# A change to a kernel

A Trainium2 kernel in Tile. Each change is traced through the code before it is run; then its result is given, and at the end why.

## The inputs

From the reference program:

~~~python
D_MODEL = 2048
BATCH = 1
SEQ = 256
DEPTH = 1
HEAD_DIM = D_MODEL // 16
FOX_HEADS = 6
SWA_HEADS = 6
SWA_KV_HEADS = 2
MEM_HEADS = 4
MEM_LEN = 256
WINDOW = 128
Q_BLOCK = 128
D_FF = 5632
EPS = 1e-6
NEG_INF = -1e30
FOX_W = FOX_HEADS * HEAD_DIM
SWA_Q_W = SWA_HEADS * HEAD_DIM
SWA_KV_W = SWA_KV_HEADS * HEAD_DIM
MEM_W = MEM_HEADS * HEAD_DIM
MIX_WIDTH = FOX_W + SWA_Q_W + MEM_W
IN_SPLITS = [FOX_W, FOX_W, FOX_W, FOX_HEADS, SWA_Q_W, SWA_KV_W, SWA_KV_W, MEM_W]
IN_WIDTH = int(sum(IN_SPLITS))
IN_CUTS = [int(c) for c in np.cumsum(IN_SPLITS)[:-1]]
kernel_name = "hybrid_fox_swa_memory_macaron"
_drawn_inputs = setup_inputs
def setup_inputs(seed: int = 0) -> dict:
    key = jax.random.key(seed)
    ks = jax.random.split(key, 32)
    f32 = jnp.float32
    def w(k, shape, fan_in):
        return jax.random.normal(k, shape, f32) * (fan_in ** -0.5)
    def gain(k, shape):
        return 1.0 + 0.02 * jax.random.normal(k, shape, f32)
    L = DEPTH
    return {
        "x": jax.random.normal(ks[0], (BATCH, SEQ, D_MODEL), f32),
        "mem": jax.random.normal(ks[1], (BATCH, MEM_LEN, D_MODEL), f32),
        "ffn1_norm": gain(ks[2], (L, D_MODEL)),
        "ffn1_gate": w(ks[3], (L, D_MODEL, D_FF), D_MODEL),
        "ffn1_up": w(ks[4], (L, D_MODEL, D_FF), D_MODEL),
        "ffn1_down": w(ks[5], (L, D_FF, D_MODEL), D_FF),
        "mix_norm": gain(ks[6], (L, D_MODEL)),
        "mem_norm": gain(ks[7], (L, D_MODEL)),
        "w_in": w(ks[8], (L, D_MODEL, IN_WIDTH), D_MODEL),
        "forget_bias": jax.random.uniform(ks[9], (L, FOX_HEADS), f32, 1.0, 4.0),
        "w_mem_k": w(ks[10], (L, D_MODEL, MEM_W), D_MODEL),
        "w_mem_v": w(ks[11], (L, D_MODEL, MEM_W), D_MODEL),
        "fox_q_gain": gain(ks[12], (L, HEAD_DIM)),
        "fox_k_gain": gain(ks[13], (L, HEAD_DIM)),
        "swa_q_gain": gain(ks[14], (L, HEAD_DIM)),
        "swa_k_gain": gain(ks[15], (L, HEAD_DIM)),
        "swa_sinks": jax.random.normal(ks[16], (L, SWA_HEADS), f32),
        "mem_q_gain": gain(ks[17], (L, HEAD_DIM)),
        "mem_k_gain": gain(ks[18], (L, HEAD_DIM)),
        "w_out": w(ks[19], (L, MIX_WIDTH, D_MODEL), MIX_WIDTH),
        "ffn2_norm": gain(ks[20], (L, D_MODEL)),
        "ffn2_gate": w(ks[21], (L, D_MODEL, D_FF), D_MODEL),
        "ffn2_up": w(ks[22], (L, D_MODEL, D_FF), D_MODEL),
        "ffn2_down": w(ks[23], (L, D_FF, D_MODEL), D_FF),
    }
def setup_inputs(seed=0):
    import zlib
    import numpy as np
    out = dict(_drawn_inputs(seed))
    spreads = {}
    factors = {'ffn1_norm': 6.214,
     'mix_norm': 6.513,
     'mem_norm': 8.0,
     'fox_q_gain': 8.0,
     'fox_k_gain': 8.0,
     'swa_q_gain': 8.0,
     'swa_k_gain': 8.0,
     'swa_sinks': 103.597,
     'mem_q_gain': 8.0,
     'mem_k_gain': 8.0,
     'ffn2_norm': 7.552}
    for name, (base, spread) in spreads.items():
        noise = np.random.default_rng([zlib.crc32(name.encode()), seed]).standard_normal(out[name].shape)
        drawn = base * np.exp(spread * noise) if base else spread * noise
        out[name] = __import__('jax').numpy.asarray(drawn.astype(out[name].dtype))
    for name, factor in factors.items():
        out[name] = (out[name] * factor).astype(out[name].dtype)
    return out
~~~

## The kernel

This version passes the check below.

~~~python
from contextlib import ExitStack
import concourse.bass as bass
import concourse.tile as tile
from concourse import mybir
from concourse.masks import make_identity
from concourse._compat import with_exitstack
F32 = mybir.dt.float32
F32R = mybir.dt.float32r
I32 = mybir.dt.int32
AF = mybir.ActivationFunctionType
ALU = mybir.AluOpType
AX = mybir.AxisListType
PSUM = bass.MemoryType.PSUM
P = 128
D = 2048
NK = D // P
SEQ = 256
NT = SEQ // P
DFF = 5632
NF = DFF // P
HD = 128
NEG = -1e30
EPS = 1e-6
KB = 2
RSQRT_SEED = float(0x5F3759DF)
FOX_Q, FOX_K, FOX_V, FOX_F = 0, 768, 1536, 2304
SWA_Q, SWA_K, SWA_V, MEM_Q = 2310, 3078, 3334, 3590
class Lanes:
    def __init__(self):
        self.queue, self.free, self.lane, self.done = [], [], [None, None], set()
    def put(self, name, make, needs=()):
        self.queue.append((name, make, needs))
    def run(self, name, gen):
        self.free.append([name, gen, 0])
    def _step(self, item):
        item[2] -= 1
        if item[2] > 0:
            return True
        try:
            item[2] = next(item[1])
            return True
        except StopIteration:
            self.done.add(item[0])
            return False
    def tick(self):
        self.free = [i for i in self.free if self._step(i)]
        started = False
        for n in range(2):
            if self.lane[n] is None and not started:
                for q in self.queue:
                    if all(d in self.done for d in q[2]):
                        self.queue.remove(q)
                        self.lane[n] = [q[0], q[1](f"l{n}"), 0]
                        started = True
                        break
            if self.lane[n] is not None and not self._step(self.lane[n]):
                self.lane[n] = None
    def finish(self, *names):
        while not all(n in self.done for n in names):
            self.tick()
@with_exitstack
def hybrid_layer(ctx, tc, x, mem, ffn1_norm, ffn1_gate, ffn1_up, ffn1_down, mix_norm, mem_norm,
                 w_in, forget_bias, w_mem_k, w_mem_v, fox_q_gain, fox_k_gain, swa_q_gain,
                 swa_k_gain, swa_sinks, mem_q_gain, mem_k_gain, w_out, ffn2_norm, ffn2_gate,
                 ffn2_up, ffn2_down, out):
    nc = tc.nc
    x, mem, out = x[0], mem[0], out[0]
    gate1, up1, down1 = ffn1_gate[0], ffn1_up[0], ffn1_down[0]
    gate2, up2, down2 = ffn2_gate[0], ffn2_up[0], ffn2_down[0]
    w_in, w_mem_k, w_mem_v, w_out = w_in[0], w_mem_k[0], w_mem_v[0], w_out[0]
    cpool = ctx.enter_context(tc.tile_pool(name="const", bufs=1))
    r1 = ctx.enter_context(tc.tile_pool(name="r1", bufs=1))
    wpool = ctx.enter_context(tc.tile_pool(name="w", bufs=2))
    small = ctx.enter_context(tc.tile_pool(name="small", bufs=3))
    shift = ctx.enter_context(tc.tile_pool(name="shift", bufs=1))
    shift.tile([P, 8], F32, name="shift")
    ps = ctx.enter_context(tc.tile_pool(name="ps", bufs=1, space=PSUM))
    dpool = ctx.enter_context(tc.tile_pool(name="scratch", bufs=1, space=bass.MemoryType.DRAM))
    def psum(tag, name):
        return ps.tile([P, 2, 512], F32, tag=tag, bufs=2 if tag == "acc" else 1, name=name)
    lanes = Lanes()
    XLOAD = {}
    opening = ExitStack()
    opening.enter_context(tc.manual_schedule())
    x_sb = cpool.tile([P, NT, D], F32, name="x_sb")
    xv = x.rearrange("(t p) d -> p t d", p=P)
    graw1 = cpool.tile([NK, P], F32, name="graw1")
    def load_x(queue, k0, nk):
        cols = slice(k0 * P, (k0 + nk) * P)
        queue.dma_start(x_sb[:, :, cols], xv[:, :, cols])
    load_x(nc.sync, 0, 2)
    nc.scalar.dma_start(graw1, ffn1_norm[0].rearrange("(k p) -> k p", p=P))
    load_x(nc.scalar, 2, 2)
    first_w = [wpool.tile([P, KB, 512], F32, tag="raw", bufs=4, name=f"first_w{i}") for i in range(2)]
    for k in range(2 * KB):
        nc.sync.dma_start(first_w[k // KB][:, k % KB, :], gate1[k * P:(k + 1) * P, 0:512])
    load_x(nc.sync, 4, 2)
    ident = cpool.tile([P, P], F32, name="ident")
    make_identity(nc, ident)
    ones = cpool.tile([P, P], F32, name="ones")
    nc.gpsimd.memset(ones, 1.0)
    warm = cpool.tile([P, 1], F32, name="warm")
    nc.scalar.activation(warm, ones[:, 0:1], AF.Silu)
    gT = cpool.tile([P, 4 * NK + 6], F32, name="gT")
    idle = psum("l1", "idle")
    for _ in range(10):
        nc.tensor.transpose(idle[:, 0, 0:P], ident, ident)
    gps = psum("l1", "gps1")
    nc.tensor.transpose(gps[:, 0, 0:NK], graw1, ident[0:NK, 0:NK])
    nc.vector.tensor_copy(gT[:, 0:NK], gps[:, 0, 0:NK])
    G_FFN1, G_MIX, G_MEM, G_FFN2, G_HEAD = 0, 16, 32, 48, 64
    NG = 3 * NK + 6
    graw = cpool.tile([NG, P], F32, name="graw")
    bias6 = cpool.tile([P, 6], F32, name="bias6")
    sink6 = cpool.tile([P, 6], F32, name="sink6")
    nsink6 = cpool.tile([P, 6], F32, name="nsink6")
    tri3 = cpool.tile([P, 3 * P], F32, name="tri3")
    tri = tri3[:, 0:P]
    cmask = cpool.tile([P, 3 * P], F32, name="cmask")
    dist = cpool.tile([P, 3 * P], F32, name="dist")
    def constants(tag):
        for i, g in enumerate((mix_norm, mem_norm, ffn2_norm)):
            nc.gpsimd.dma_start(graw[i * NK:(i + 1) * NK, :], g[0].rearrange("(k p) -> k p", p=P))
        for i, g in enumerate((fox_q_gain, fox_k_gain, swa_q_gain, swa_k_gain, mem_q_gain, mem_k_gain)):
            nc.gpsimd.dma_start(graw[3 * NK + i:3 * NK + i + 1, :], g)
        nc.gpsimd.dma_start(bias6, forget_bias.to_broadcast([P, 6]))
        nc.gpsimd.dma_start(sink6, swa_sinks.to_broadcast([P, 6]))
        nc.gpsimd.memset(tri3, 1.0)
        for i in range(2):
            nc.gpsimd.affine_select(out=tri3[:, i * P:(i + 1) * P], in_=tri3[:, i * P:(i + 1) * P],
                                    compare_op=ALU.is_ge, fill=0.0, base=0, pattern=[[1, P]],
                                    channel_multiplier=-1)
        nc.gpsimd.memset(cmask, 0.0)
        for i in (0, 2):
            nc.gpsimd.affine_select(out=cmask[:, i * P:(i + 1) * P], in_=cmask[:, i * P:(i + 1) * P],
                                    compare_op=ALU.is_ge, fill=NEG, base=0, pattern=[[-1, P]],
                                    channel_multiplier=1)
        nc.gpsimd.iota(dist[:, 0:P], pattern=[[-1, P]], base=0, channel_multiplier=1,
                       allow_small_or_imprecise_dtypes=True)
        nc.gpsimd.iota(dist[:, P:3 * P], pattern=[[-1, 2 * P]], base=P, channel_multiplier=1,
                       allow_small_or_imprecise_dtypes=True)
        for i, (base, mult, step) in enumerate(((0, 1, -1), (-1, -1, 1), (0, 1, -1))):
            nc.gpsimd.affine_select(out=dist[:, i * P:(i + 1) * P], in_=dist[:, i * P:(i + 1) * P],
                                    compare_op=ALU.is_ge, fill=1e33, base=base, pattern=[[step, P]],
                                    channel_multiplier=mult)
        yield 4
        gp = psum(tag, "gps")
        nc.tensor.transpose(gp[:, 0, 0:NG], graw, ident[0:NG, 0:NG])
        yield 1
        nc.vector.tensor_copy(gT[:, NK:NK + NG], gp[:, 0, 0:NG])
        for i in (0, 2, 4):
            nc.vector.tensor_scalar(out=gT[:, 64 + i:65 + i], in0=gT[:, 64 + i:65 + i],
                                    scalar1=float(HD) ** -0.5, scalar2=None, op0=ALU.mult)
        tc.keep_in_program_order(
            nc.vector.tensor_scalar(out=nsink6, in0=sink6, scalar1=-1.0, scalar2=None, op0=ALU.mult))
    def rsqrt(ss, n, inv, name):
        v = small.tile([P, 16], F32, tag="rs_v", name=f"v_{name}")[:, :n]
        t = small.tile([P, 16], I32, tag="rs_t", name=f"t_{name}")[:, :n]
        y = small.tile([P, 16], I32, tag="rs_y", name=f"y_{name}")[:, :n]
        nc.vector.tensor_scalar(out=v, in0=ss, scalar1=inv, scalar2=EPS, op0=ALU.mult, op1=ALU.add)
        nc.vector.tensor_scalar(out=t, in0=v.bitcast(I32), scalar1=1, scalar2=None,
                                op0=ALU.logical_shift_right)
        nc.vector.tensor_scalar(out=y, in0=t, scalar1=-1.0, scalar2=RSQRT_SEED, op0=ALU.mult, op1=ALU.add)
        nc.vector.tensor_scalar(out=v, in0=v, scalar1=-0.5, scalar2=None, op0=ALU.mult)
        yf, tf = y.bitcast(F32), t.bitcast(F32)
        for _ in range(3):
            nc.vector.tensor_tensor(out=tf, in0=yf, in1=yf, op=ALU.mult)
            nc.vector.tensor_tensor(out=tf, in0=tf, in1=v, op=ALU.mult)
            nc.vector.scalar_tensor_tensor(out=yf, in0=tf, scalar=1.5, in1=yf, op0=ALU.add, op1=ALU.mult)
        return yf
    def load_w(w, k0, nk, c0, width, name):
        raw = wpool.tile([P, KB, 512], F32, tag="raw", bufs=4, name=f"raw_{name}")
        hi = wpool.tile([P, KB, 512], F32R, tag="hi", bufs=3, name=f"hi_{name}")
        lo = wpool.tile([P, KB, 512], F32R, tag="lo", bufs=3, name=f"lo_{name}")
        r, h, l = (t[:, :nk, :width] for t in (raw, hi, lo))
        nc.sync.dma_start(
            r, w[k0 * P:(k0 + nk) * P, c0:c0 + width].rearrange("(k p) c -> p k c", p=P))
        nc.scalar.copy(h, r)
        nc.vector.tensor_tensor(out=l, in0=r, in1=h.bitcast(F32), op=ALU.subtract)
        return h, l
    def split(dst_hi, dst_lo, src):
        nc.scalar.copy(dst_hi, src)
        nc.vector.tensor_tensor(out=dst_lo, in0=src, in1=dst_hi.bitcast(F32), op=ALU.subtract)
    def transpose_chunk(xT, src, k0, nk, g0, name, pause=1, hi_dve=False, tag2=None):
        def stages(tag):
            sv, dst = src(), xT()
            tp = psum(tag, f"tp_{name}").rearrange("p a b -> p (a b)").rearrange("p (k s) -> p k s", k=4)
            tv = [tp[:, k, :] for k in range(4)]
            if tag2 and nk > 1:
                tp2 = psum(tag2, f"tq_{name}")
                tp2 = tp2.rearrange("p a b -> p (a b)").rearrange("p (k s) -> p k s", k=4)
                tv = [(tp2 if k % 2 else tp)[:, k // 2, :] for k in range(4)]
            for k in range(nk):
                for t in range(NT):
                    nc.tensor.transpose(tv[k][:, t * P:(t + 1) * P], sv[:, t, k * P:(k + 1) * P], ident)
            if pause:
                yield pause
            for k in range(nk):
                g = gT[:, g0 + k0 + k:g0 + k0 + k + 1]
                if hi_dve:
                    nc.vector.tensor_scalar(out=dst[:, k0 + k, 0, :], in0=tv[k], scalar1=g, scalar2=None,
                                            op0=ALU.mult)
                else:
                    nc.scalar.activation(dst[:, k0 + k, 0, :], tv[k], AF.Copy, scale=g)
                nc.vector.scalar_tensor_tensor(out=dst[:, k0 + k, 1, :], in0=tv[k], scalar=g,
                                               in1=dst[:, k0 + k, 0, :].bitcast(F32), op0=ALU.mult,
                                               op1=ALU.subtract)
            yield 1
        return stages
    def quad_transposes(dst, src):
        sv = src.rearrange("p t (k b s) -> p b t k s", b=4, s=32)
        dv = dst.rearrange("p k (t a s) -> p a t k s", t=NT, s=32)
        for a in range(4):
            for b in range(4):
                tc.keep_in_program_order(
                    nc.vector.transpose(out=dv[32 * b:32 * b + 32, a], in_=sv[32 * a:32 * a + 32, b]))
                if b % 2:
                    yield 1
    def square_sums(ss, src, c):
        for t in range(NT):
            junk = small.tile([P, 512], F32, tag="junk", bufs=2, name="junk")
            tc.keep_in_program_order(
                nc.scalar.activation(junk, src[:, t, :], AF.Square, accum_out=ss[:, t, c:c + 1]))
    def row_rstd(ss, name):
        tot = small.tile([P, NT], F32, tag="rowtot", name=f"tot_{name}")
        nc.vector.tensor_reduce(out=tot, in_=ss, axis=AX.X, op=ALU.add)
        return rsqrt(tot, NT, 1.0 / D, name)
    def mm_rows(acc, aT, kt, wh, wl, first, last):
        w = wh.shape[-1]
        for t in range(NT):
            hi, lo = aT[:, kt, 0, t * P:(t + 1) * P], aT[:, kt, 1, t * P:(t + 1) * P]
            nc.tensor.matmul(acc[:, t, :w], hi, wh, start=first, stop=False)
            nc.tensor.matmul(acc[:, t, :w], hi, wl, start=False, stop=False)
            nc.tensor.matmul(acc[:, t, :w], lo, wh, start=False, stop=last)
    def project(acc, aT, w, c0, width, kts, nk_all, done, name, before=None):
        for k0, n in kts:
            k = k0
            while k < k0 + n:
                b = min(KB, k0 + n - k)
                if before:
                    before(k)
                wh, wl = load_w(w, k, b, c0, width, f"{name}_{k}")
                for j in range(b):
                    mm_rows(acc, aT, k + j, wh[:, j, :], wl[:, j, :], done == 0, done == nk_all - 1)
                    done += 1
                k += b
                lanes.tick()
        return done
    def project_end(acc, aT, w, c0, k0, n, name, landed):
        tiles = []
        for k in range(k0, k0 + n, KB):
            wh, wl = load_w(w, k, KB, c0, 512, f"{name}_{k}")
            tiles += [(wh[:, j, :], wl[:, j, :]) for j in range(KB)]
        for t in range(NT):
            for j, (wh, wl) in enumerate(tiles):
                hi, lo = (aT[:, k0 + j, i, t * P:(t + 1) * P] for i in range(2))
                nc.tensor.matmul(acc[:, t, :], hi, wh, start=False, stop=False)
                nc.tensor.matmul(acc[:, t, :], hi, wl, start=False, stop=False)
                nc.tensor.matmul(acc[:, t, :], lo, wh, start=False, stop=j == n - 1)
            for c, width in ((0, 256), (256, 256)) if t else ((0, 512),):
                landed(t, c, width)
        lanes.tick()
    def project_first(acc, aT, w, x_tiles, ordered, name):
        pairs = [[wpool.tile([P, KB, 512], F32R, tag=tag, bufs=3, name=f"{tag}_{name}_{2 * i}")
                  for tag in ("hi", "lo")] for i in range(2)]
        def split_one(k):
            h, l = (t[:, k % KB, :] for t in pairs[k // KB])
            split(h, l, first_w[k // KB][:, k % KB, :])
            return h, l
        def batch(k):
            if k in XLOAD:
                load_x(nc.sync, *XLOAD[k])
            return load_w(w, k, KB, 0, 512, f"{name}_{k}")
        x_tiles(0)
        wh, wl = split_one(0)
        x_tiles(1)
        for a, v in ((0, wh), (1, wh), (0, wl)):
            for t in range(NT):
                nc.tensor.matmul(acc[:, t, :], aT[:, 0, a, t * P:(t + 1) * P], v, start=a == 0 and v is wh,
                                 stop=False)
        one = split_one(1)
        x_tiles(2)
        mm_rows(acc, aT, 1, *one, False, False)
        lanes.tick()
        two, three = split_one(2), split_one(3)
        mm_rows(acc, aT, 2, *two, False, False)
        nxt = batch(4)
        x_tiles(4)
        mm_rows(acc, aT, 3, *three, False, False)
        lanes.tick()
        for k in range(4, NK, KB):
            (wh, wl), nxt = nxt, batch(k + KB) if k + KB < NK else None
            if k == 6:
                ordered()
            x_tiles(k + KB)
            for j in range(KB):
                mm_rows(acc, aT, k + j, wh[:, j, :], wl[:, j, :], False, k + j == NK - 1)
            lanes.tick()
    def ffn(xT, before, first, stats, wg, wu, wd, after, last, name):
        with tc.tile_pool(name=f"h_{name}", bufs=1, reuse_waits="tile") as hpool, \
                tc.tile_pool(name=f"ht_{name}", bufs=2, reuse_waits="tile") as htmp:
            hT = hpool.tile([P, NF, 2, SEQ], F32R, name=f"hT_{name}")
            def transpose_h(j, h):
                raw = htmp.tile([P, 4, SEQ], F32, tag="raw", bufs=1, name=f"hr_{name}{j}")
                yield from quad_transposes(raw, h)
                for b in range(2):
                    f = slice(4 * j + 2 * b, 4 * j + 2 * b + 2)
                    split(hT[:, f, 0, :], hT[:, f, 1, :], raw[:, 2 * b:2 * b + 2, :])
                    yield 1
            rstd = None
            for j in range(DFF // 512):
                acc = psum("acc", f"g{name}{j}")
                if j == 0 and first:
                    project_first(acc, xT, wg, *first, f"{name}g{j}")
                else:
                    project(acc, xT, wg, j * 512, 512, [(0, NK)], NK, 0, f"{name}g{j}",
                            None if j else before)
                if j == 0:
                    rstd = stats()
                g = htmp.tile([P, NT, 512], F32, tag="g", bufs=2, name=f"gs{name}{j}")
                for t in range(NT):
                    nc.scalar.activation(g[:, t, :], acc[:, t, :], AF.Silu, scale=rstd[:, t:t + 1])
                acc = psum("acc", f"u{name}{j}")
                project(acc, xT, wu, j * 512, 512, [(0, NK)], NK, 0, f"{name}u{j}")
                for t in range(NT):
                    nc.vector.scalar_tensor_tensor(out=g[:, t, :], in0=acc[:, t, :],
                                                   scalar=rstd[:, t:t + 1], in1=g[:, t, :],
                                                   op0=ALU.mult, op1=ALU.mult)
                lanes.run(f"hT{name}{j}", transpose_h(j, g))
            def before_d(k):
                if k >= NF - 4:
                    lanes.finish(f"hT{name}{DFF // 512 - 1}")
            for c in range(4):
                acc = psum("acc", f"d{name}{c}")
                def landed(t, c0, width):
                    xc = x_sb[:, t, c * 512 + c0:c * 512 + c0 + width]
                    nc.vector.scalar_tensor_tensor(out=xc, in0=acc[:, t, c0:c0 + width], scalar=0.5, in1=xc,
                                                   op0=ALU.mult, op1=ALU.add)
                    after(c, t, c0, width)
                ending = 2 if last and c == 3 else 0
                project(acc, hT, wd, c * 512, 512, [(0, NF - ending)], NF, 0, f"{name}d{c}",
                        None if c else before_d)
                if ending:
                    project_end(acc, hT, wd, c * 512, NF - ending, ending, f"{name}d{c}", landed)
                else:
                    for t in range(NT):
                        landed(t, 0, 512)
    def xchunk(c):
        return x_sb[:, :, c * 512:(c + 1) * 512]
    ss0 = cpool.tile([P, NT, 4], F32, name="ss0")
    ss1 = cpool.tile([P, NT, 4], F32, name="ss1")
    ssm = cpool.tile([P, NT, 4], F32, name="ssm")
    ss2 = cpool.tile([P, NT, 4], F32, name="ss2")
    x0T = r1.tile([P, NK, 2, SEQ], F32R, tag="r1", name="x0T")
    XLOAD.update({6: (6, 2), 8: (8, 4), 10: (12, 4)})
    XTRANS = {0: (0, 1), 1: (1, 1), 2: (2, 2), 4: (4, 2), 6: (6, 2), 8: (8, 4), 12: (12, 4)}
    def x_tiles(k):
        if k in XTRANS:
            k0, nk = XTRANS[k]
            cut = x_sb[:, :, k0 * P:(k0 + nk) * P]
            tags = ("l1", "l0") if k0 == 1 else ("l0", "l1")
            for _ in transpose_chunk(lambda: x0T, lambda: cut, k0, nk, G_FFN1, f"x0_{k0}", 0, k0 == 0,
                                     tags[1])(tags[0]):
                pass
    def sum_stages(ss, src, c, wait=None):
        yield 2 + c if wait is None else wait
        square_sums(ss, src(c), c)
    def after_x0T():
        yield 7
    for c in range(4):
        lanes.run(f"ss0_{c}", sum_stages(ss0, xchunk, c, 4 + c))
    lanes.run("x0T", after_x0T())
    lanes.put("consts", constants, ("x0T",))
    memv = mem.rearrange("(t p) d -> p t d", p=P)
    memTs = []
    def mem_raw(c):
        raw = wpool.tile([P, NT, 512], F32, tag="raw", bufs=4, name=f"mraw{c}")
        nc.sync.dma_start(raw, memv[:, :, c * 512:(c + 1) * 512])
        return raw
    def mem_stages_T(c):
        def stages(tag):
            raw = mem_raw(c)
            yield 3
            yield from transpose_chunk(lambda: memTs[0], lambda: raw, 4 * c, 4, G_MEM, f"mem{c}")(tag)
            square_sums(ssm, raw, c)
        return stages
    def after1(c, t, c0, width):
        if t == 0:
            return
        if c == 0:
            memTs.append(r1.tile([P, NK, 2, SEQ], F32R, tag="r1", name="memT"))
        if c < 2:
            for i in (2 * c, 2 * c + 1):
                lanes.put(f"memT{i}", mem_stages_T(i), ("consts",))
        square_sums(ss1, xchunk(c), c)
    def stats0():
        lanes.finish(*(f"ss0_{c}" for c in range(4)))
        return row_rstd(ss0, "x0")
    ffn(x0T, None, (x_tiles, opening.close), stats0, gate1, up1, down1, after1, False, "a")
    memT = memTs[0]
    lanes.finish("memT3")
    with tc.tile_pool(name="mix", bufs=1, reuse_waits="tile") as mx, \
            tc.tile_pool(name="mixt", bufs=2, reuse_waits="tile") as mt:
        rm = row_rstd(ssm, "mem")
        def heads_T(acc, nh, r, gi, dst, name, off=0):
            q = mt.tile([P, NT, 512], F32, tag="q", name=f"q_{name}")
            s = small.tile([P, NT, 4], F32, tag="hs", name=f"hs_{name}")
            cols = lambda h: slice(off + h * HD, off + (h + 1) * HD)
            nc.vector.memset(s, 1.0)
            for t in range(NT):
                for h in range(nh):
                    junk = small.tile([P, HD], F32, tag="junkh", bufs=2, name="junkh")
                    nc.scalar.activation(junk, acc[:, t, cols(h)], AF.Square, scale=r[:, t:t + 1],
                                         accum_out=s[:, t, h:h + 1])
                yield 1
            rq = rsqrt(s.rearrange("p t h -> p (t h)"), NT * 4, 1.0 / HD, name)
            rq = rq.rearrange("p (t h) -> p t h", t=NT)
            nc.vector.tensor_tensor(out=rq, in0=rq, in1=r[:, :, None].to_broadcast([P, NT, 4]),
                                    op=ALU.mult)
            yield 2
            for t in range(NT):
                for h in range(nh):
                    nc.scalar.activation(q[:, t, h * HD:(h + 1) * HD], acc[:, t, cols(h)], AF.Copy,
                                         scale=rq[:, t, h:h + 1])
            yield 2
            tv = acc.rearrange("p a b -> p (a b)")[:, :nh * SEQ].rearrange("p (h s) -> p h s", h=nh)
            for h in range(nh):
                for t in range(NT):
                    nc.tensor.transpose(tv[:, h, t * P:(t + 1) * P], q[:, t, h * HD:(h + 1) * HD], ident)
            yield 1
            nc.scalar.activation(dst, tv, AF.Copy, scale=gT[:, G_HEAD + gi:G_HEAD + gi + 1])
        mkT = mx.tile([P, 4, SEQ], F32, name="mkT")
        mv = mx.tile([P, NT, 512], F32, name="mv")
        x1T = mx.tile([P, NK, 2, SEQ], F32R, name="x1T")
        for c in range(4):
            lanes.put(f"x1T{c}", transpose_chunk(lambda: x1T, lambda c=c: xchunk(c), 4 * c, 4, G_MIX,
                                                 f"x1_{c}"))
        r1s = row_rstd(ss1, "x1")
        acc = psum("acc", "mk")
        project(acc, memT, w_mem_k, 0, 512, [(0, NK)], NK, 0, "mk")
        lanes.run("mk", heads_T(acc, 4, rm, 5, mkT, "mk"))
        acc = psum("acc", "mv")
        project(acc, memT, w_mem_v, 0, 512, [(0, NK)], NK, 0, "mv")
        lanes.finish("x1T3", "mk")
        qkv = r1.tile([P, 32 * SEQ], F32, tag="r1", name="qkv")
        slots = qkv.rearrange("p (n s) -> p n s", s=SEQ)
        mqT, fqT, fkT = slots[:, 0:4, :], slots[:, 4:10, :], slots[:, 10:16, :]
        sqT, skT = slots[:, 16:22, :], slots[:, 22:24, :]
        fv = slots[:, 24:30, :].rearrange("p n s -> p (n s)").rearrange("p (t w) -> p t w", t=NT)
        sv = slots[:, 30:32, :]
        mixT = mx.tile([P, 16, 2, SEQ], F32R, name="mixT")
        z = mx.tile([P, NT, 6], F32, name="z")
        lf = mx.tile([P, NT, 6], F32, name="lf")
        cq = mx.tile([P, NT, 6], F32, name="cq")
        nck_all = mx.tile([P, 6, 3 * P], F32, name="nck_all")
        nck = nck_all[0:6, 0, :]
        nck_dram = dpool.tile([6, 3 * P], F32, name="nck_dram")
        def rows(acc, r, dst, c0=0):
            for t in range(NT):
                w = dst.shape[-1]
                nc.scalar.activation(dst[:, t, :], acc[:, t, c0:c0 + w], AF.Copy, scale=r[:, t:t + 1])
            yield 1
        def chunk(c0, width, name):
            acc = psum("acc", name)
            project(acc, x1T, w_in, c0, width, [(0, NK)], NK, 0, name)
            return acc
        def put_heads(h0, po):
            split(mixT[:, h0:h0 + 2, 0, :], mixT[:, h0:h0 + 2, 1, :], po[:, :, 0:SEQ])
        def normalise(p, sm, segs, name):
            ri = small.tile([P, NT, 2], F32, tag="ri", name=f"ri_{name}")
            nc.vector.reciprocal(out=ri, in_=sm)
            for i in range(2):
                for t in range(NT):
                    nc.vector.tensor_scalar(out=p[:, i, segs[t]], in0=p[:, i, segs[t]],
                                            scalar1=ri[:, t, i:i + 1], scalar2=None, op0=ALU.mult)
        def add_mask():
            yield 6
            for h in range(6):
                nc.vector.tensor_tensor(out=nck_all[:, h, :], in0=nck_all[:, h, :], in1=cmask, op=ALU.add)
                yield 1
        def forget(tag):
            nc.vector.scalar_tensor_tensor(out=lf, in0=z, scalar=-1.0, in1=z, op0=ALU.mult, op1=ALU.min)
            nc.scalar.activation(lf, lf, AF.Exp)
            nc.scalar.activation(lf, lf, AF.Ln, bias=1.0)
            nc.vector.scalar_tensor_tensor(out=lf, in0=z, scalar=0.0, in1=lf, op0=ALU.min, op1=ALU.subtract)
            yield 3
            cp = psum(tag, "cps")
            nc.tensor.matmul(cp[:, 0, 0:6], tri, lf[:, 0, :], start=True, stop=True)
            nc.tensor.matmul(cp[:, 0, 8:14], ones, lf[:, 0, :], start=True, stop=False)
            nc.tensor.matmul(cp[:, 0, 8:14], tri, lf[:, 1, :], start=False, stop=True)
            nc.tensor.matmul(cp[0:6, 1, 0:3 * P], lf[:, 0, :], tri3, start=True, stop=False)
            nc.tensor.matmul(cp[0:6, 1, 2 * P:3 * P], lf[:, 1, :], tri, start=False, stop=True)
            yield 1
            for t in range(NT):
                nc.vector.tensor_copy(cq[:, t, :], cp[:, 0, 8 * t:8 * t + 6])
            nc.vector.tensor_scalar(out=nck, in0=cp[0:6, 1, 0:3 * P], scalar1=-1.0, scalar2=None,
                                    op0=ALU.mult)
            nc.gpsimd.dma_start(nck_dram, nck)
            nc.gpsimd.dma_start(nck_all.rearrange("p h s -> p (h s)"),
                              nck_dram.rearrange("h s -> (h s)")[None, :].to_broadcast([P, 6 * 3 * P]))
            lanes.run("mask", add_mask())
        SEG = (slice(0, P), slice(P, 3 * P))
        def logits(tag, h0, qT, kT, fox, name):
            sp = psum(tag, f"s_{name}")
            for i in range(2):
                q, k = qT(h0 + i), kT(h0 + i)
                for t, keys in enumerate((k[:, 0:P], k)):
                    nc.tensor.matmul(sp[:, i, SEG[t]], q[:, t * P:(t + 1) * P], keys, start=True, stop=True)
            if fox:
                s = mx.tile([P, 2, 3 * P], F32, name=f"ss_{name}")
            else:
                s = mt.tile([P, 2, 512], F32, tag="s", name=f"ss_{name}")[:, :, 0:3 * P]
            nm = small.tile([P, NT, 2], F32, tag="nm", name=f"nm_{name}")
            sm = small.tile([P, NT, 2], F32, tag="sm", name=f"sm_{name}")
            yield 3
            for i in range(2):
                if fox:
                    for t in range(NT):
                        nc.vector.scalar_tensor_tensor(
                            out=s[:, i, SEG[t]], in0=sp[:, i, SEG[t]], scalar=cq[:, t, h0 + i:h0 + i + 1],
                            in1=nck_all[:, h0 + i, SEG[t]], op0=ALU.add, op1=ALU.add)
                else:
                    slope = 2.0 ** (-8.0 * (h0 + i + 1) / 6)
                    nc.vector.scalar_tensor_tensor(out=s[:, i, :], in0=dist, scalar=-slope,
                                                   in1=sp[:, i, 0:3 * P], op0=ALU.mult, op1=ALU.add)
            for t in range(NT):
                nc.vector.tensor_reduce(out=nm[:, t, :], in_=s[:, :, SEG[t]], axis=AX.X, op=ALU.max,
                                        negate=True)
            if not fox:
                nc.vector.tensor_tensor(out=nm, in0=nm,
                                        in1=nsink6[:, None, h0:h0 + 2].to_broadcast([P, NT, 2]),
                                        op=ALU.min)
            yield 3
            if not fox:
                es = small.tile([P, NT, 2], F32, tag="es", name=f"es_{name}")
                nc.vector.tensor_tensor(out=es, in0=nm,
                                        in1=sink6[:, None, h0:h0 + 2].to_broadcast([P, NT, 2]),
                                        op=ALU.add)
                nc.scalar.activation(es, es, AF.Exp)
            for i in range(2):
                for t in range(NT):
                    nc.scalar.activation(s[:, i, SEG[t]], s[:, i, SEG[t]], AF.Exp,
                                         bias=nm[:, t, i:i + 1], accum_out=sm[:, t, i:i + 1])
            yield 3
            if not fox:
                nc.vector.tensor_tensor(out=sm, in0=sm, in1=es, op=ALU.add)
            normalise(s, sm, SEG, name)
            yield 1
            pp = psum(tag, f"pt_{name}")
            for i in range(2):
                for j in range(3):
                    nc.tensor.transpose(pp[:, i, j * P:(j + 1) * P], s[:, i, j * P:(j + 1) * P], ident)
            yield 1
            pTs[name] = s
            nc.scalar.copy(s, pp[:, :, 0:3 * P])
            yield 1
        pTs = {}
        def values(tag, h0, v, mix0, name):
            po = psum(tag, f"o_{name}")
            pT = pTs[name]
            for i in range(2):
                v0, v1 = v(h0 + i)
                nc.tensor.matmul(po[:, i, 0:SEQ], v0, pT[:, i, 0:SEQ], start=True, stop=False)
                nc.tensor.matmul(po[:, i, P:SEQ], v1, pT[:, i, SEQ:3 * P], start=False, stop=True)
            yield 2
            put_heads(mix0 + h0, po)
        def fox_logits(h0):
            return lambda tag: logits(tag, h0, lambda h: fqT[:, h, :], lambda h: fkT[:, h, :], True,
                                      f"f{h0}")
        def fox_values(h0):
            return lambda tag: values(tag, h0, lambda h: (fv[:, 0, h * HD:(h + 1) * HD],
                                                          fv[:, 1, h * HD:(h + 1) * HD]), 0, f"f{h0}")
        def swa_pair(h0):
            def v(h):
                g = h // 3
                return sv[:, 0, g * HD:(g + 1) * HD], sv[:, 1, g * HD:(g + 1) * HD]
            def stages(tag):
                yield from logits(tag, h0, lambda h: sqT[:, h, :], lambda h: skT[:, h // 3, :], False,
                                  f"w{h0}")
                yield from values(tag, h0, v, 6, f"w{h0}")
            return stages
        def mem_pair(h0):
            return lambda tag: mem_stages(tag, h0)
        def mem_stages(tag, h0):
            name = f"m{h0}"
            sp = psum(tag, f"s_{name}")
            for i in range(2):
                for t in range(NT):
                    nc.tensor.matmul(sp[:, i, t * SEQ:(t + 1) * SEQ], mqT[:, h0 + i, t * P:(t + 1) * P],
                                     mkT[:, h0 + i, :], start=True, stop=True)
            nm = small.tile([P, 2, NT], F32, tag="nmm", name=f"nm_{name}")
            yield 2
            nc.vector.tensor_reduce(out=nm, in_=sp.rearrange("p i (t s) -> p i t s", t=NT), axis=AX.X,
                                    op=ALU.max, negate=True)
            s = mt.tile([P, 2, 512], F32, tag="s", name=f"ss_{name}")
            sm = small.tile([P, NT, 2], F32, tag="sm", name=f"sm_{name}")
            segs = [slice(t * SEQ, (t + 1) * SEQ) for t in range(NT)]
            yield 1
            for i in range(2):
                for t in range(NT):
                    nc.scalar.activation(s[:, i, segs[t]], sp[:, i, segs[t]], AF.Exp,
                                         bias=nm[:, i, t:t + 1], accum_out=sm[:, t, i:i + 1])
            yield 1
            normalise(s, sm, segs, name)
            yield 3
            pp = psum(tag, f"pt_{name}")
            for i in range(2):
                for t in range(NT):
                    for k in range(2):
                        nc.tensor.transpose(pp[:, i, k * SEQ + t * P:k * SEQ + (t + 1) * P],
                                            s[:, i, t * SEQ + k * P:t * SEQ + (k + 1) * P], ident)
            yield 2
            pT = s
            nc.scalar.copy(pT, pp)
            yield 1
            po = psum(tag, f"o_{name}")
            for i in range(2):
                for k in range(2):
                    nc.tensor.matmul(po[:, i, 0:SEQ], mv[:, k, (h0 + i) * HD:(h0 + i + 1) * HD],
                                     pT[:, i, k * SEQ:(k + 1) * SEQ], start=k == 0, stop=k == 1)
            yield 1
            put_heads(12 + h0, po)
        lanes.run("mv", rows(acc, rm, mv))
        acc = chunk(MEM_Q, 512, "mq")
        lanes.run("mq", heads_T(acc, 4, r1s, 4, mqT, "mq"))
        for h in (0, 2):
            lanes.put(f"m{h}", mem_pair(h), ("mk", "mv", "mq"))
        acc = chunk(FOX_F, 390, "sqa")
        for t in range(NT):
            nc.vector.scalar_tensor_tensor(out=z[:, t, :], in0=acc[:, t, 0:6], scalar=r1s[:, t:t + 1],
                                           in1=bias6, op0=ALU.mult, op1=ALU.add)
        lanes.run("sqa", heads_T(acc, 3, r1s, 2, sqT[:, 0:3, :], "sqa", 6))
        lanes.put("forget", forget)
        acc = chunk(SWA_K, 512, "skv")
        lanes.run("sv", rows(acc, r1s, sv, 256))
        lanes.run("sk", heads_T(acc, 2, r1s, 3, skT, "sk"))
        lanes.put("w0", swa_pair(0), ("sqa", "sk", "sv"))
        acc = chunk(SWA_Q + 384, 384, "sqb")
        lanes.run("sqb", heads_T(acc, 3, r1s, 2, sqT[:, 3:6, :], "sqb"))
        for h in (2, 4):
            lanes.put(f"w{h}", swa_pair(h), ("sqa", "sqb", "sk", "sv"))
        for half, (a, b) in (("a", (0, 3)), ("b", (3, 6))):
            for g, (c0, dst) in enumerate(((FOX_Q, fqT), (FOX_K, fkT))):
                name = f"f{'qk'[g]}{half}"
                acc = chunk(c0 + a * HD, 384, name)
                lanes.run(name, heads_T(acc, 3, r1s, g, dst[:, a:b, :], name))
            if half == "a":
                lanes.put("f0", fox_logits(0), ("mask", "fqa", "fka"))
            else:
                for h in (2, 4):
                    lanes.put(f"f{h}", fox_logits(h), ("mask", "fqa", "fka", "fqb", "fkb"))
        for half, a in (("a", 0), ("b", 384)):
            acc = chunk(FOX_V + a, 384, f"fv{half}")
            lanes.run(f"fv{half}", rows(acc, r1s, fv[:, :, a:a + 384]))
            if half == "a":
                lanes.put("v0", fox_values(0), ("f0", "fva"))
            else:
                for h in (2, 4):
                    lanes.put(f"v{h}", fox_values(h), (f"f{h}", "fva", "fvb"))
        lanes.finish("w0", "w2", "w4", "m0", "m2")
        early, late = [(6, 10)], [(0, 6)]
        accs, done = [], []
        for c in range(2):
            accs.append(psum("acc", f"wo{c}"))
            done.append(project(accs[c], mixT, w_out, c * 512, 512, early, 16, 0, f"wo{c}e"))
        lanes.finish("v0", "v2", "v4")
        x2T = r1.tile([P, NK, 2, SEQ], F32R, tag="r1", name="x2T")
        for c in range(4):
            if c < 2:
                acc = accs[c]
                project(acc, mixT, w_out, c * 512, 512, late, 16, done[c], f"wo{c}l")
            else:
                acc = psum("acc", f"wo{c}")
                project(acc, mixT, w_out, c * 512, 512, [(0, 16)], 16, 0, f"wo{c}")
            xc = xchunk(c)
            nc.vector.tensor_tensor(out=xc, in0=acc, in1=xc, op=ALU.add)
            lanes.put(f"bT{c}", transpose_chunk(lambda: x2T, lambda c=c: xchunk(c), 4 * c, 4, G_FFN2,
                                                f"x2_{c}"))
            lanes.run(f"ss2_{c}", sum_stages(ss2, xchunk, c, 3))
        lanes.finish("bT2")
    ov = out.rearrange("(t p) d -> p t d", p=P)
    def store(c, t, c0, width):
        cols = slice(c * 512 + c0, c * 512 + c0 + width)
        (nc.sync, nc.scalar)[t ^ (c0 > 0)].dma_start(ov[:, t, cols], x_sb[:, t, cols])
    def stats2():
        lanes.finish("ss2_3")
        return row_rstd(ss2, "x2")
    ffn(x2T, lambda k: lanes.finish("bT3") if k == 12 else None, None, stats2, gate2, up2, down2, store, True, "b")
_INS = ["x", "mem", "ffn1_norm", "ffn1_gate", "ffn1_up", "ffn1_down", "mix_norm", "mem_norm", "w_in",
        "forget_bias", "w_mem_k", "w_mem_v", "fox_q_gain", "fox_k_gain", "swa_q_gain", "swa_k_gain",
        "swa_sinks", "mem_q_gain", "mem_k_gain", "w_out", "ffn2_norm", "ffn2_gate", "ffn2_up",
        "ffn2_down"]
_OUTS = [((1, 256, 2048), "float32")]
def kernel(**inputs):
    import numpy as _np
    import concourse.bacc as _bacc
    import concourse.tile as _tile
    from concourse import mybir as _mybir
    from concourse.bass_utils import run_bass_kernel_spmd as _run
    nc = _bacc.Bacc("TRN2", target_bir_lowering=False, num_devices=1)
    arrays, args = {}, []
    for name in _INS:
        a = _np.ascontiguousarray(inputs[name])
        arrays[f"in_{name}_dram"] = a
        args.append(nc.dram_tensor(f"in_{name}_dram", a.shape, _mybir.dt.from_np(a.dtype), kind="ExternalInput").ap())
    for i, (shape, dtype) in enumerate(_OUTS):
        dt = _mybir.dt.from_np(_np.dtype(dtype))
        args.append(nc.dram_tensor(f"out_{i}_dram", shape, dt, kind="ExternalOutput").ap())
    with _tile.TileContext(nc) as tc:
        hybrid_layer(tc, *args)
    r = _run(nc, [arrays], core_ids=[0])
    got = tuple(r.results[0][f"out_{i}_dram"] for i in range(len(_OUTS)))
    return got[0]
~~~

## The check

Each version is built for the chip and then run in the instruction-level simulator with its race detector on. The run must end, and the outputs must be finite and agree with the reference within bounds. A version can fail by a data race, a semaphore race, a deadlock, NaN or inf, wrong values, a read of memory that it has not written, or a refusal by the build. The simulator fills memory that was never written with NaN and refuses most reads of bytes that still belong to an earlier tile. Tile gives a tile its slot at its first write; tiles of one tag take their slots in the order in which the code first writes them, while other ready work may be reordered; a deadlock over slots is found when the kernel is built.

## Change 1, to the kernel above

~~~diff
--- before.py
+++ after.py
@@ -207,15 +207,34 @@
                                                op1=ALU.subtract)
             yield 1
         return stages
-    def quad_transposes(dst, src):
-        sv = src.rearrange("p t (k b s) -> p b t k s", b=4, s=32)
-        dv = dst.rearrange("p k (t a s) -> p a t k s", t=NT, s=32)
+    def turn(dst, tmp, src, name):
+        for t in range(NT):
+            tc.keep_in_program_order(
+                nc.vector.transpose(
+                    out=tmp.rearrange("p (t b k s) -> p t k b s", b=4, t=NT, s=32)[:, t],
+                    in_=src[:, t, :].rearrange("p (k b f) -> p k b f", b=4, f=32)))
+        yield 2
+        far = dpool.tile([NT, 4, 32, 4, P], F32, tag="far", bufs=2, name=f"far_{name}")
         for a in range(4):
-            for b in range(4):
-                tc.keep_in_program_order(
-                    nc.vector.transpose(out=dv[32 * b:32 * b + 32, a], in_=sv[32 * a:32 * a + 32, b]))
-                if b % 2:
-                    yield 1
+            nc.sync.dma_start(far[:, :, :, a, :].rearrange("t b f n -> f (t b) n"),
+                              tmp[32 * a:32 * a + 32, :].rearrange("f (c n) -> f c n", n=P))
+        yield 2
+        nc.sync.dma_start(dst.rearrange("p (t n) -> p t n", t=NT), far.rearrange("t b f a n -> (b f) t (a n)"))
+        yield 3
+    def turned(dst):
+        return dst.rearrange("p (c k s) -> p k c s", c=4 * NT, s=32)
+    def turn_chunk(xT, src, tiles, k0, g0, name):
+        sv, dst, (tmp, raw) = src(), xT(), tiles()
+        yield from turn(raw, tmp, sv, name)
+        rv = turned(raw)
+        for k in range(4):
+            g = gT[:, g0 + k0 + k:g0 + k0 + k + 1]
+            hi, lo = (dst[:, k0 + k, i, :].rearrange("p (c s) -> p c s", s=32) for i in range(2))
+            nc.scalar.activation(hi, rv[:, k], AF.Copy, scale=g)
+            nc.vector.scalar_tensor_tensor(out=lo, in0=rv[:, k], scalar=g, in1=hi.bitcast(F32), op0=ALU.mult,
+                                           op1=ALU.subtract)
+            if k % 2:
+                yield 1
     def square_sums(ss, src, c):
         for t in range(NT):
             junk = small.tile([P, 512], F32, tag="junk", bufs=2, name="junk")
@@ -296,16 +315,20 @@
             for j in range(KB):
                 mm_rows(acc, aT, k + j, wh[:, j, :], wl[:, j, :], False, k + j == NK - 1)
             lanes.tick()
-    def ffn(xT, before, first, stats, wg, wu, wd, after, last, name):
+    def ffn(xT, before, first, stats, wg, wu, wd, after, beside, last, name):
         with tc.tile_pool(name=f"h_{name}", bufs=1, reuse_waits="tile") as hpool, \
                 tc.tile_pool(name=f"ht_{name}", bufs=2, reuse_waits="tile") as htmp:
             hT = hpool.tile([P, NF, 2, SEQ], F32R, name=f"hT_{name}")
+            def turn_tiles(n):
+                return [htmp.tile([P, 4 * SEQ], F32, tag=f"turn{i}", bufs=1, name=f"turn{i}_{n}")
+                        for i in range(2)]
             def transpose_h(j, h):
-                raw = htmp.tile([P, 4, SEQ], F32, tag="raw", bufs=1, name=f"hr_{name}{j}")
-                yield from quad_transposes(raw, h)
-                for b in range(2):
-                    f = slice(4 * j + 2 * b, 4 * j + 2 * b + 2)
-                    split(hT[:, f, 0, :], hT[:, f, 1, :], raw[:, 2 * b:2 * b + 2, :])
+                tmp, raw = turn_tiles(f"h{name}{j}")
+                yield from turn(raw, tmp, h, f"h{name}{j}")
+                for b in (0, 2):
+                    f = slice(4 * j + b, 4 * j + b + 2)
+                    split(*(hT[:, f, i, :].rearrange("p k (c s) -> p k c s", s=32) for i in range(2)),
+                          turned(raw)[:, b:b + 2])
                     yield 1
             rstd = None
             for j in range(DFF // 512):
@@ -345,6 +368,10 @@
                 else:
                     for t in range(NT):
                         landed(t, 0, 512)
+                if beside and c == 0:
+                    beside(htmp, turn_tiles)
+            if beside:
+                lanes.finish("memT")
     def xchunk(c):
         return x_sb[:, :, c * 512:(c + 1) * 512]
     ss0 = cpool.tile([P, NT, 4], F32, name="ss0")
@@ -373,32 +400,26 @@
     lanes.put("consts", constants, ("x0T",))
     memv = mem.rearrange("(t p) d -> p t d", p=P)
     memTs = []
-    def mem_raw(c):
-        raw = wpool.tile([P, NT, 512], F32, tag="raw", bufs=4, name=f"mraw{c}")
-        nc.sync.dma_start(raw, memv[:, :, c * 512:(c + 1) * 512])
-        return raw
-    def mem_stages_T(c):
-        def stages(tag):
-            raw = mem_raw(c)
-            yield 3
-            yield from transpose_chunk(lambda: memTs[0], lambda: raw, 4 * c, 4, G_MEM, f"mem{c}")(tag)
+    def mem_stages_T(htmp, turn_tiles):
+        for c in range(4):
+            raw = htmp.tile([P, NT, 512], F32, tag="g", bufs=2, name=f"mraw{c}")
+            nc.sync.dma_start(raw, memv[:, :, c * 512:(c + 1) * 512])
+            yield 4
+            yield from turn_chunk(lambda: memTs[0], lambda: raw, lambda: turn_tiles(f"m{c}"), 4 * c, G_MEM, f"m{c}")
             square_sums(ssm, raw, c)
-        return stages
+            yield 1
+    def mem_turns(htmp, turn_tiles):
+        lanes.finish("consts")
+        memTs.append(r1.tile([P, NK, 2, SEQ], F32R, tag="r1", name="memT"))
+        lanes.run("memT", mem_stages_T(htmp, turn_tiles))
     def after1(c, t, c0, width):
-        if t == 0:
-            return
-        if c == 0:
-            memTs.append(r1.tile([P, NK, 2, SEQ], F32R, tag="r1", name="memT"))
-        if c < 2:
-            for i in (2 * c, 2 * c + 1):
-                lanes.put(f"memT{i}", mem_stages_T(i), ("consts",))
-        square_sums(ss1, xchunk(c), c)
+        if t == NT - 1:
+            square_sums(ss1, xchunk(c), c)
     def stats0():
         lanes.finish(*(f"ss0_{c}" for c in range(4)))
         return row_rstd(ss0, "x0")
-    ffn(x0T, None, (x_tiles, opening.close), stats0, gate1, up1, down1, after1, False, "a")
+    ffn(x0T, None, (x_tiles, opening.close), stats0, gate1, up1, down1, after1, mem_turns, False, "a")
     memT = memTs[0]
-    lanes.finish("memT3")
     with tc.tile_pool(name="mix", bufs=1, reuse_waits="tile") as mx, \
             tc.tile_pool(name="mixt", bufs=2, reuse_waits="tile") as mt:
         rm = row_rstd(ssm, "mem")
@@ -432,16 +453,21 @@
         mkT = mx.tile([P, 4, SEQ], F32, name="mkT")
         mv = mx.tile([P, NT, 512], F32, name="mv")
         x1T = mx.tile([P, NK, 2, SEQ], F32R, name="x1T")
-        for c in range(4):
-            lanes.put(f"x1T{c}", transpose_chunk(lambda: x1T, lambda c=c: xchunk(c), 4 * c, 4, G_MIX,
-                                                 f"x1_{c}"))
+        def tiles(n):
+            return [mt.tile([P, 4 * SEQ], F32, tag="s", name=f"turn{i}_{n}") for i in range(2)]
+        def turn_x(xT, name, g0, c):
+            return turn_chunk(lambda: xT, lambda: xchunk(c), lambda: tiles(f"{name}{c}"), 4 * c, g0, f"{name}{c}")
+        def turns_x1():
+            for c in range(4):
+                yield from turn_x(x1T, "x1", G_MIX, c)
+        lanes.run("x1T", turns_x1())
         r1s = row_rstd(ss1, "x1")
         acc = psum("acc", "mk")
         project(acc, memT, w_mem_k, 0, 512, [(0, NK)], NK, 0, "mk")
         lanes.run("mk", heads_T(acc, 4, rm, 5, mkT, "mk"))
         acc = psum("acc", "mv")
         project(acc, memT, w_mem_v, 0, 512, [(0, NK)], NK, 0, "mv")
-        lanes.finish("x1T3", "mk")
+        lanes.finish("mk")
         qkv = r1.tile([P, 32 * SEQ], F32, tag="r1", name="qkv")
         slots = qkv.rearrange("p (n s) -> p n s", s=SEQ)
         mqT, fqT, fkT = slots[:, 0:4, :], slots[:, 4:10, :], slots[:, 10:16, :]
@@ -462,7 +488,8 @@
             yield 1
         def chunk(c0, width, name):
             acc = psum("acc", name)
-            project(acc, x1T, w_in, c0, width, [(0, NK)], NK, 0, name)
+            project(acc, x1T, w_in, c0, width, [(0, NK)], NK, 0, name,
+                    lambda k: k == 12 and lanes.finish("x1T"))
             return acc
         def put_heads(h0, po):
             split(mixT[:, h0:h0 + 2, 0, :], mixT[:, h0:h0 + 2, 1, :], po[:, :, 0:SEQ])
@@ -509,7 +536,8 @@
             if fox:
                 s = mx.tile([P, 2, 3 * P], F32, name=f"ss_{name}")
             else:
-                s = mt.tile([P, 2, 512], F32, tag="s", name=f"ss_{name}")[:, :, 0:3 * P]
+                s = mt.tile([P, 4 * SEQ], F32, tag="s", name=f"ss_{name}")
+                s = s.rearrange("p (i s) -> p i s", i=2)[:, :, 0:3 * P]
             nm = small.tile([P, NT, 2], F32, tag="nm", name=f"nm_{name}")
             sm = small.tile([P, NT, 2], F32, tag="sm", name=f"sm_{name}")
             yield 3
@@ -592,7 +620,7 @@
             yield 2
             nc.vector.tensor_reduce(out=nm, in_=sp.rearrange("p i (t s) -> p i t s", t=NT), axis=AX.X,
                                     op=ALU.max, negate=True)
-            s = mt.tile([P, 2, 512], F32, tag="s", name=f"ss_{name}")
+            s = mt.tile([P, 4 * SEQ], F32, tag="s", name=f"ss_{name}").rearrange("p (i s) -> p i s", i=2)
             sm = small.tile([P, NT, 2], F32, tag="sm", name=f"sm_{name}")
             segs = [slice(t * SEQ, (t + 1) * SEQ) for t in range(NT)]
             yield 1
@@ -674,10 +702,12 @@
                 project(acc, mixT, w_out, c * 512, 512, [(0, 16)], 16, 0, f"wo{c}")
             xc = xchunk(c)
             nc.vector.tensor_tensor(out=xc, in0=acc, in1=xc, op=ALU.add)
-            lanes.put(f"bT{c}", transpose_chunk(lambda: x2T, lambda c=c: xchunk(c), 4 * c, 4, G_FFN2,
-                                                f"x2_{c}"))
+            if c < 3:
+                lanes.run(f"bT{c}", turn_x(x2T, "x2", G_FFN2, c))
+            else:
+                lanes.put(f"bT{c}", transpose_chunk(lambda: x2T, lambda: xchunk(3), 12, 4, G_FFN2, "x2_3"))
             lanes.run(f"ss2_{c}", sum_stages(ss2, xchunk, c, 3))
-        lanes.finish("bT2")
+        lanes.finish("bT0", "bT1", "bT2")
     ov = out.rearrange("(t p) d -> p t d", p=P)
     def store(c, t, c0, width):
         cols = slice(c * 512 + c0, c * 512 + c0 + width)
@@ -685,7 +715,7 @@
     def stats2():
         lanes.finish("ss2_3")
         return row_rstd(ss2, "x2")
-    ffn(x2T, lambda k: lanes.finish("bT3") if k == 12 else None, None, stats2, gate2, up2, down2, store, True, "b")
+    ffn(x2T, lambda k: lanes.finish("bT3") if k == 12 else None, None, stats2, gate2, up2, down2, store, None, True, "b")
 _INS = ["x", "mem", "ffn1_norm", "ffn1_gate", "ffn1_up", "ffn1_down", "mix_norm", "mem_norm", "w_in",
         "forget_bias", "w_mem_k", "w_mem_v", "fox_q_gain", "fox_k_gain", "swa_q_gain", "swa_k_gain",
         "swa_sinks", "mem_q_gain", "mem_k_gain", "w_out", "ffn2_norm", "ffn2_gate", "ffn2_up",
~~~

### Trace

1. Inventory, in diff order.
 - `quad_transposes` is replaced by `turn`: two 128-partition VectorE transposes, four DMAs into DRAM tile `far` (tag `far`, bufs=2), one DMA back. `turned` and `turn_chunk` are new.
 - `ffn` gains `beside`; htmp tag `raw` becomes `turn0` and `turn1` (4096 B each, bufs=1). `transpose_h` splits through `turned`.
 - After down column 0, `beside` runs; `lanes.finish("memT")` comes at the end of the pool.
 - Mem chunks now land in htmp tag `g` rather than wpool `raw`; one generator `memT` replaces four queue items.
 - `x1T` is built by one free generator using mt tag `s` (bufs=2). `lanes.finish("x1T3", "mk")` becomes `lanes.finish("mk")`; `chunk` gets a `before` that finishes `x1T` at k == 12.
 - The `s` tiles become `[P, 4 * SEQ]` with a view.
 - `bT0` to `bT2` become free generators; `bT3` stays a PSUM chunk. The finish names all three.

2. Does `turn` place the elements rightly? Each 32x32 block is transposed within its own partitions, as the Trainium skill says of the VectorE transpose (a 4x4 grid of independent blocks). So `tmp[32a+f, (t b k s)] = src[32a+s, t, (k b f)]`. The store gives `far[t,b,f,a,(k s)]`, with (t b) merging at strides 65536 = 4 x 16384. The load gives `raw[(b f), t, (a k s)]`. `turned` reads c = (t a), so the token is 32c+s = 128t+32a+s, and the partition is the feature within chunk k. The mapping is right.

3. Shapes and engines: the transposes are SBUF to SBUF with three free dims, the innermost 32. The DMAs step partitions in dim 0 only: `tmp[32 * a:32 * a + 32, :]` is [32, 8, 128], and the load destination is [128, 2, 512]. Legal. The load follows the four stores through the tracked tile `far`, so their order does not rest on the shared queue; Tile places the waits.

4. Space in the ffn, per partition: const with x_sb 16384 + 7200, r1 32768, w 40960, small 6368, shift 32, giving 103712. hT is 44 x 2 x 256 x 4 = 90112. htmp is g 8192 + turn 8192 = 16384. Sum 210208. The unchanged mix scope is 103712 + 92352 + 16384 = 212448, larger, and it already fits within the limit of about 208 KiB.

5. Can two `transpose_h` runs collide on `turn0`/`turn1`? One run takes yields 2, 2, 3, 1, 1, nine ticks or so. Between two runs lie a gate and an up projection, 8 + 8 ticks. No overlap; `before_d` finishes the last one before column 0 of down ends.

6. `memT`: per chunk 4+2+2+3+1+1+1 = 14 ticks, 56 for four, against 66 in down columns 1 to 3. The chunks are serial, so the turn tiles are reused one at a time. `lanes.finish("memT")` precedes the pool's end, and `square_sums(ssm, raw, c)` is inside the generator. `x0T` has no reader left when memT takes r1.

7. `bT0`..`bT2` on tag `s` with two slots. bT0 writes tmp at tick 1, stores at 3, loads raw at 5, computes at 8 and 9. bT1 starts at tick 4 (column 1 late gives three ticks): its tmp takes slot B while bT0's raw takes slot A, whose tmp was last read at tick 3. bT1's raw at 8 takes B, its tmp read at 6. bT2 starts at tick 12, after bT0's raw was read at 9. No cycle. `lanes.finish("bT0", "bT1", "bT2")` stands before the mt pool closes.

8. `x1T`: who writes its bytes before the first read? The removed wait was `lanes.finish("x1T3", "mk")`, which stood before every `chunk`. Now only `lambda k: k == 12 and lanes.finish("x1T")` holds. Is x1T up to kt 11 written by then? Ticks are counted from `lanes.run("x1T", turns_x1())`.
 - `_step` runs a generator n ticks after `yield n`. A chunk started at tick s stores at s+2, loads at s+4, writes its first two kt at s+7 and the next two at s+8; the next chunk starts at s+9.
 - Chunk 0 starts at 1: kt 0,1 at tick 8, kt 2,3 at 9. Chunk 1 starts at 10: kt 4,5 at 17, kt 6,7 at 18. Chunk 2 starts at 19: kt 8,9 at 26, kt 10,11 at 27. Chunk 3 starts at 28: 35 and 36.

9. Ticks of the main code. Project "mk" gives 16/2 = 8 ticks (1 to 8), "mv" another 8 (9 to 16). Does `lanes.finish("mk")` add any? `heads_T` for mk steps at 9, 10, 11, 13, 15 and ends at 16, so it is done already and adds none. No other tick lies between there and `acc = chunk(MEM_Q, 512, "mq")`.
 - k=0 is emitted after tick 16 (kt 0,1 written at 8); k=2 after 17; k=4 after 18 (written at 17); k=6 after 19 (written at 18).
 - k=8 is emitted after tick 20: `mm_rows` reads `aT[:, 8, ...]` and `aT[:, 9, ...]`, whose writes are emitted at tick 26. k=10, after tick 21, reads kt 10,11, emitted at 27.
 - Only at k=12 does the finish call drive the rest.

10. Can Tile repair this? Dependencies follow the traced code order. The matmul at kt 8 is traced before any write of those bytes, so no read-after-write edge exists; the later write gets a write-after-read edge on the matmul, which keeps it behind the read. So reordering cannot place the write first. x1T lies in the `mix` pool, over space the closed ffn pools held; the kt 8 bytes were not written under this tile.

11. Remaining places: the `s` views keep size 4096 B and pitch 512 per i. `bT3` is still finished at k == 12 in the second ffn, where bT0 to bT2 cover kt 0 to 11 in full. Column 0 there is sound, unlike `chunk`.

12. Weighing: the transposition itself, space and slots hold. The certain fault is the mq projection's read of x1T kt 8 to 11 ahead of their writes, six ticks early on the fixed tick count. The forecast is a refused read of unwritten bytes, or bytes of an earlier tile.

Verdict before the run: it reads memory that it has not written, or goes out of bounds (chance of passing: 4 in 100).

### Result

The version read memory that it had not written, or went out of bounds.

~~~text
RuntimeError: Attempt to read data for sbuf tensor x1T_5422 (id: 897) accessed memory that's potentially conflicting with
  - hT_a_132 (line 321, id: 26)
~~~

## Trying a fix

Step 9 found it: the mq projection reads kt 8 to 11 before their writes are emitted. The message's reader is x1T_5422 (id: 897); the unwritten bytes still belong to hT_a_132 (line 321, id: 26). The wait must come at k == 8.

~~~diff
--- before.py
+++ after.py
@@ -490,5 +490,5 @@
             acc = psum("acc", name)
             project(acc, x1T, w_in, c0, width, [(0, NK)], NK, 0, name,
-                    lambda k: k == 12 and lanes.finish("x1T"))
+                    lambda k: k == 8 and lanes.finish("x1T"))
             return acc
         def put_heads(h0, po):
~~~

At k == 8 the finish call drives x1T through kt 15 before the reads of kt 8 are emitted. The earlier reads hold: kt 4,5 are written at tick 17 and read after 18, kt 6,7 at 18 and read after 19. No space or slot is added, and the memory pairs are queued later. What remains is a fault in the later x2 turns or in timing-dependent slots that the refused read hid; the traced order shows none. Chance of passing: 89 in 100.

The patched version passed the check.

The pass confirms that waiting at `k == 8` closes the fault in the simulator, and that the turned values and the x2 turns hold there; the patched version was not run on a chip. The patch cures the fault. It also traces chunk 3 ahead of the mq trips k=8 and k=10, which do not need it. The guard need not stand at `k == 8` exactly: at any earlier trip it would also put the writes first. kt 0 to 7 still rest on tick counts alone.

## Why change 1 failed

The deciding rule is Tile's: it takes dependencies from the order in which the code is traced, so a matmul traced before the write of its operand depends on no such write. Before the change, `lanes.finish("x1T3", "mk")` stood ahead of every `chunk`, so all of x1T was traced before its first reader.

A chip would be harmed: by the code, the matmuls would multiply old `hT_a` bytes as x1T.

The trace in hindsight. Steps 8, 9 and 10 decided it, and they hold on a recount. The sum of 210208 bytes in step 4 and the 56 against 66 ticks of step 6 also recount. The failing run already showed that the build accepted the new space and operands; a deadlock over slots is found when the kernel is built, so that bears out the "No cycle" of step 7. It could not settle the element mapping of step 2, since it stopped before any output. The patched version did: its outputs agree with the reference. No second fault showed.

To carry over. When a finish before a consumer loop is replaced by a wait at one later trip, count in ticks when each earlier trip's slice is written and when its read is traced; a guard at `k == 12` says nothing for kt 8 to 11.
